# A change to a kernel

A Trainium2 kernel in raw Bass. Each change is traced through the code before it is run; then its result is given, and at the end why.

## The inputs

From the reference program:

~~~python
D_MODEL = 1024
BATCH = 1
SEQ = 1024
DEPTH = 1
MLA_HEADS = 8
MLA_NOPE = 64
MLA_ROPE = 32
MLA_V = 64
MLA_Q_RANK = 256
MLA_KV_RANK = 128
ROPE_THETA = 10000.0
DIFF_HEADS = 4
DIFF_HEAD_DIM = 64
DIFF_V = 2 * DIFF_HEAD_DIM
T5_BUCKETS = 32
T5_MAX_DIST = 128
N_EXPERTS = 32
TOP_K = 4
D_EXPERT = 1024
SWIGLU_LIMIT = 7.0
SWIGLU_ALPHA = 1.702
Q_BLOCK = 128
EXPERT_BLOCK = 128
NORM_EPS = 1e-5
NEG_INF = -1e30
OFF_KV = MLA_Q_RANK
OFF_DQ = OFF_KV + MLA_KV_RANK + MLA_ROPE
OFF_DK = OFF_DQ + DIFF_HEADS * 2 * DIFF_HEAD_DIM
OFF_DV = OFF_DK + DIFF_HEADS * 2 * DIFF_HEAD_DIM
OFF_GATE = OFF_DV + DIFF_HEADS * DIFF_V
IN_TOTAL = OFF_GATE + 2 * D_MODEL
IN_SPLITS = (OFF_KV, OFF_DQ, OFF_DK, OFF_DV, OFF_GATE)
kernel_name = "hybrid_mla_diffattn_t5_moe"
_drawn_inputs = setup_inputs
def setup_inputs(seed: int = 0) -> dict:
    key = jax.random.key(seed)
    ks = jax.random.split(key, 24)
    f32 = jnp.float32
    def nrm(k, shape, scale):
        return jax.random.normal(k, shape, f32) * scale
    mla_q_out = MLA_HEADS * (MLA_NOPE + MLA_ROPE)
    mla_kv_out = MLA_HEADS * (MLA_NOPE + MLA_V)
    x = jax.random.normal(ks[0], (BATCH, SEQ, D_MODEL), f32)
    offset = jax.random.randint(ks[1], (BATCH, 1), 0, 4096, dtype=jnp.int32)
    positions = (offset + jnp.arange(SEQ, dtype=jnp.int32)[None, :]).astype(jnp.int32)
    return {
        "x": x,
        "positions": positions,
        "norm_mix": 1.0 + nrm(ks[2], (DEPTH, D_MODEL), 0.02),
        "w_in": nrm(ks[3], (DEPTH, D_MODEL, IN_TOTAL), D_MODEL ** -0.5),
        "mla_q_norm": 1.0 + nrm(ks[4], (DEPTH, MLA_Q_RANK), 0.02),
        "w_q_b": nrm(ks[5], (DEPTH, MLA_Q_RANK, mla_q_out), MLA_Q_RANK ** -0.5),
        "mla_kv_norm": 1.0 + nrm(ks[6], (DEPTH, MLA_KV_RANK), 0.02),
        "w_kv_b": nrm(ks[7], (DEPTH, MLA_KV_RANK, mla_kv_out), MLA_KV_RANK ** -0.5),
        "diff_lambda": nrm(ks[8], (DEPTH, 4, DIFF_HEAD_DIM), 0.1),
        "diff_subln": 1.0 + nrm(ks[9], (DEPTH, DIFF_V), 0.02),
        "rel_bias": nrm(ks[10], (T5_BUCKETS, DIFF_HEADS), 0.5),
        "w_up_mla": nrm(ks[11], (DEPTH, MLA_HEADS * MLA_V, D_MODEL), (MLA_HEADS * MLA_V) ** -0.5),
        "w_up_diff": nrm(ks[12], (DEPTH, DIFF_HEADS * DIFF_V, D_MODEL), (DIFF_HEADS * DIFF_V) ** -0.5),
        "w_out": nrm(ks[13], (DEPTH, D_MODEL, D_MODEL), D_MODEL ** -0.5),
        "norm_ffn": 1.0 + nrm(ks[14], (DEPTH, D_MODEL), 0.02),
        "w_router": nrm(ks[15], (DEPTH, D_MODEL, N_EXPERTS), D_MODEL ** -0.5),
        "b_router": nrm(ks[16], (DEPTH, N_EXPERTS), 0.01),
        "w1": nrm(ks[17], (DEPTH, N_EXPERTS, D_MODEL, 2 * D_EXPERT), D_MODEL ** -0.5),
        "b1": nrm(ks[18], (DEPTH, N_EXPERTS, 2 * D_EXPERT), 0.02),
        "w2": nrm(ks[19], (DEPTH, N_EXPERTS, D_EXPERT, D_MODEL), D_EXPERT ** -0.5),
        "b2": nrm(ks[20], (DEPTH, N_EXPERTS, D_MODEL), 0.02),
        "norm_final": 1.0 + nrm(ks[21], (D_MODEL,), 0.02),
    }
def setup_inputs(seed=0):
    import zlib
    import numpy as np
    out = dict(_drawn_inputs(seed))
    spreads = {}
    factors = {'mla_q_norm': 4.626,
     'mla_kv_norm': 4.683,
     'b1': 16.43,
     'b2': 18.856,
     'norm_final': 20.755,
     'diff_subln': 16.491,
     'b_router': 3.928,
     'norm_ffn': 4.101}
    for name, (base, spread) in spreads.items():
        noise = np.random.default_rng([zlib.crc32(name.encode()), seed]).standard_normal(out[name].shape)
        drawn = base * np.exp(spread * noise) if base else spread * noise
        out[name] = __import__('jax').numpy.asarray(drawn.astype(out[name].dtype))
    for name, factor in factors.items():
        out[name] = (out[name] * factor).astype(out[name].dtype)
    return out
~~~

## The kernel

This version passes the check below. Parts that the changes do not touch are left out, as marked.

~~~python
from contextlib import ExitStack
import numpy as np
import concourse.bass as bass
from concourse import mybir
F32 = mybir.dt.float32
I32 = mybir.dt.int32
U32 = mybir.dt.uint32
ALU = mybir.AluOpType
ACT = mybir.ActivationFunctionType
AX = mybir.AxisListType.X
P = 128
SEQ = 1024
D = 1024
KT = D // P
TT = SEQ // P
HALF = 512
# ... lines 17 to 21 left out
DIFF_HEADS, DIFF_DIM, DIFF_V = 4, 64, 128
LAMBDA_INIT = 0.8 - 0.6
BUCKETS, MAX_DIST = 32, 128
MLA_SCALE = float(HEAD_QK) ** -0.5
# ... lines 26 to 32 left out
EXPERTS, TOP_K, D_EXP = 32, 4, 1024
FT = D_EXP // P
LIMIT, ALPHA = 7.0, 1.702
JOB = 256
JH = JOB // P
LIST = SEQ
# ... lines 39 to 45 stand in the diff
Y_MLA = 8192
Y_DIFF = 12288
R = 16384
# ... lines 49 to 61 left out
W_OUT, X_RES, H2, H2_T, X2 = R + 8192, 8192, 12288, 14336, R + 16384
W_ROUTER, B_ROUTER, LOGITS = 40960, 41216, 41248
# ... lines 64 to 69 stand in the diff
    exact = BUCKETS // 2
    nf = np.maximum(n, 1).astype(np.float32)
# ... lines 72 to 79 left out
class Core:
    def __init__(self, nc):
        self.nc = nc
class Dram:
    def __init__(self, a):
        self.x, self.positions, self.norm_mix, self.w_in = a["x"], a["positions"], a["norm_mix"], a["w_in"]
        self.mla_q_norm, self.w_q_b, self.mla_kv_norm, self.w_kv_b = a["mla_q_norm"], a["w_q_b"], a["mla_kv_norm"], a["w_kv_b"]
        self.diff_lambda, self.diff_subln, self.rel_bias = a["diff_lambda"], a["diff_subln"], a["rel_bias"]
        self.w_up_mla, self.w_up_diff, self.w_out = a["w_up_mla"], a["w_up_diff"], a["w_out"]
        self.norm_ffn, self.w_router, self.b_router = a["norm_ffn"], a["w_router"], a["b_router"]
        self.w1, self.b1, self.w2, self.b2, self.norm_final = a["w1"], a["b1"], a["w2"], a["b2"], a["norm_final"]
# ... lines 91 to 96 stand in the diff
    def step(self, ins):
        ins.then_inc(self.sem, 1)
        self.n += 1
        self.eng.wait_ge(self.sem, self.n)
# ... lines 101 to 105 left out
def parts(g, scope, n):
    g.parts = [scope.enter_context(g.nc.sbuf_tensor(f"parts{s}_{g.generation}", [P, 8 * SEQ], mybir.dt.float32r)) for s in range(n)]
    g.generation += 1
def setup(nc, ctx):
# ... lines 110 to 112 left out
    g.sem = lambda name: ctx.enter_context(nc.semaphore(name))
    g.banks = ctx.enter_context(nc.psum_tensor("banks", [P, 8 * HALF], F32))
    g.ident = g.sb("ident", [P, P])
    g.ones = g.sb("ones", [P, P])
    g.flip = g.sb("flip", [P, P])
    g.before = g.sb("before", [P, P])
# ... lines 119 to 123 left out
    g.gain_ffn = g.sb("gain_ffn", [P, KT])
# ... lines 125 to 131 left out
    g.job_expert, g.job_place, g.job_count = (g.sb(n, [P, JOBS + 2], I32) for n in ("job_expert", "job_place", "job_count"))
    g.entries, g.rows = g.sb("entries", [P, (JOBS + 2) * 2 * JH]), g.sb("rows", [P, 2 * JH], I32)
    g.w_in = [g.sem(f"w_in{s}") for s in range(RING_SLOTS)]
# ... lines 135 to 145 left out
def at(g, off, n):
    for tensor, start in zip(g.arena, SEGMENTS):
        if start <= off and off + n <= start + tensor.shape[1]:
            return tensor[:, off - start:off - start + n]
    raise ValueError("a region lies across segments of the arena")
def tiled(g, off, a, n):
    return at(g, off, a * n).rearrange("p (a n) -> p a n", a=a)
def bank(g, b, n=1):
    return g.banks[:, b * HALF:(b + n) * HALF]
def stage_norm(g, io):
    nc = g.nc
    x_in = g.x_in = [g.sem(f"x_in{s}") for s in range(4)]
# ... lines 158 to 163 stand in the diff
    with nc.Block() as block:
# ... lines 165 to 171 left out
        def _(pool):
            for m, v in ((g.ident, 0.0), (g.ones, 1.0), (g.flip, 0.0), (g.before, 1.0), (g.causal, 0.0), (g.eps, EPS)):
                pool.memset(m[:, :], v).then_inc(filled, 1)
            pool.wait_ge(filled, 6)
            for m, op, fill, base, step, mult in (
# ... lines 177 to 180 left out
                pool.affine_select(out=m[:, :], in_=m[:, :], compare_op=op, fill=fill, base=base,
                                   pattern=[[step, P]], channel_multiplier=mult).then_inc(shaped, 1)
            pool.wait_ge(shaped, 4)
        @block.scalar
        def _(act):
# ... lines 186 to 189 left out
            with act.Fori(0, 2) as i:
                for s in range(4):
# ... lines 192 to 195 left out
                    nc.scalar.activation(root[:, bass.ds(4 * i + s, 1)], total[:, bass.ds(4 * i + s, 1)], ACT.Sqrt,
                                         scale=1.0 / D, bias=g.eps[:, 0:1]).then_inc(norm_known, 1)
# ... lines 198 to 210 left out
        def _(dve):
# ... lines 212 to 218 left out
            for t in range(TT):
# ... lines 220 to 222 left out
                nc.vector.tensor_tensor(ht[:, :, t * P:(t + 1) * P], bank(g, 2 * (t % 2), 2).rearrange("p (k t) -> p k t", k=KT),
                                        g.gain_mix[:, :].unsqueeze(2).broadcast_to([P, KT, P]), ALU.mult).then_inc(ht_ready, 1)
            dve.wait_ge(ht_ready, TT)
def stage_latents(g, io):
# ... lines 227 to 229 left out
    projected, lat_out, lat_sq, lat_sum, lat_root, lat_done = (
# ... lines 231 to 236 stand in the diff
    ht = tiled(g, HT, KT, SEQ)
# ... lines 238 to 243 left out
    rows = g.rope
# ... lines 245 to 254 left out
    with nc.Block() as block:
# ... lines 256 to 345 left out
        def _(dve):
            chain = Chain(dve, steps)
            dve.wait_ge(rows_in, 6 * 16)
            turn = 2 * np.pi
# ... lines 350 to 454 left out
        chain = Chain(dve, g.general_steps, GENERAL_STEPS * i + first.n)
# ... lines 456 to 472 left out
        for to, step, col, n in ((0, NOPE, 0, NOPE), (2 * NOPE, ROPE, NOPE, ROPE),
                                 (2 * NOPE + 2 * ROPE, ROPE, NOPE + half, half),
                                 (2 * NOPE + 2 * ROPE + half, ROPE, NOPE, half)):
# ... lines 476 to 484 left out
        g.sem(n) for n in ("pair_projected", "qk_copied", "q_rotated", "rot_steps"))
# ... lines 486 to 863 left out
    h_hi_ready, h_lo_ready, w_hi_ready, w_lo_ready = (g.sem("merge_" + n) for n in ("h_hi", "h_lo", "w_hi", "w_lo"))
    made, gated, scaled, merged = (g.sem("merge_" + n) for n in ("made", "gated", "scaled", "merged"))
# ... lines 866 to 872 left out
    w_in = io.w_in.rearrange("(k p) n -> p k n", p=P)
# ... lines 874 to 936 left out
            def high(s, rounds):
                act.wait_ge(w_tile[s], 64 * rounds + 64)
                nc.scalar.activation(w_parts[:, s, 0], at(g, W_MERGE + 3072 * s, 2 * SEQ).rearrange("p (b k n) -> p b k n", b=2, k=KT),
                                     ACT.Copy).then_inc(w_hi_ready, 1)
# ... lines 941 to 975 left out
            def low(f, s):
                dve.wait_ge(w_hi_ready, f + 1)
                nc.vector.tensor_tensor(w_parts[:, s, 1], at(g, W_MERGE + 3072 * s, 2 * SEQ).rearrange("p (b k n) -> p b k n", b=2, k=KT),
                                        w_parts[:, s, 0], ALU.subtract).then_inc(w_lo_ready, 1)
# ... lines 980 to 999 left out
    v.earlier = tiled(g, EARLIER, TT + 1, EXPERTS)
    v.gates = tiled(g, GATES, TT, EXPERTS)
    v.expert_row = at(g, EXPERT_ROW, EXPERTS)
# ... lines 1003 to 1012 left out
def stage_out(g, io):
# ... lines 1014 to 1019 left out
    made, added, squared, rooted, normed, turned, h2t_ready, scored, biased, chosen = (
        g.sem("out_" + n) for n in ("made", "added", "squared", "rooted", "normed", "turned", "h2t_ready", "scored", "biased", "chosen"))
# ... lines 1022 to 1028 left out
    x2, chosen_by, earlier = v.x2, v.chosen, v.earlier
# ... lines 1030 to 1036 left out
    with nc.Block() as block:
# ... lines 1038 to 1143 left out
        def _(dve):
            chain = g.chain = Chain(dve, chain_s)
            def add(t):
# ... lines 1147 to 1215 left out
def stage_route(g, io):
    nc = g.nc
    counted, gates_turned, gates_out, bias_made, based = (
        g.sem("table_" + n) for n in ("counted", "gates_turned", "gates_out", "bias_made", "based"))
    bias_in, bias_turned = g.sem("table_bias_in"), g.sem("table_bias_turned")
    v = routing_views(g)
    cnt, more, upto = (at(g, EXPERT_ROW + 256 + 32 * n, EXPERTS) for n in range(3))
# ... lines 1223 to 1231 stand in the diff
            to_lists(g, io, pool, TT - 2)
            to_lists(g, io, pool, TT - 1)
            pool.wait_ge(g.listed, 16 * TK)
            pool.wait_ge(g.zeros, 16 * 2 * JH)
            first = g.entries[:, 0:2 * JH].rearrange("p (h c) -> p h c", c=2)
            pool.dma_start(first, io.lists[0:JOB, :].rearrange("(h p) c -> p h c", p=P)).then_inc(g.ent_in, 16)
            pool.wait_ge(g.ent_in, 16)
            nc.gpsimd.tensor_copy(g.rows[:, 0:JH], first.bitcast(I32)[:, :, 0]).then_inc(g.rows_known, 1)
            pool.wait_ge(g.rows_known, 1)
            gather_rows(g, io, pool, JH)
# ... lines 1242 to 1251 left out
        def _(pe):
            nc.tensor.matmul(bank(g, 1)[:, 0:EXPERTS], g.ones[:, :], v.earlier[:, TT, :], start=True, stop=True).then_inc(counted, 1)
            for t in range(TT):
                last = nc.tensor.transpose(bank(g, 4, 2)[0:EXPERTS, t * P:(t + 1) * P], v.gates[:, t, :], g.ident[:, :])
# ... lines 1256 to 1258 left out
            for t in range(TT):
# ... lines 1260 to 1265 left out
                if t == 4:
# ... lines 1267 to 1272 stand in the diff
            nc.scalar.activation(gates_t, bank(g, 4, 2)[0:EXPERTS], ACT.Copy).then_inc(gates_out, 1)
        @block.vector
        def _(dve):
            chain = g.chain
            def add_bias(t):
                dve.wait_ge(bias_made, t + 1)
# ... lines 1279 to 1285 stand in the diff
            chain.step(nc.vector.tensor_tensor(tri2, v.tri, more.unsqueeze(1).broadcast_to([P, EXPERTS, EXPERTS]), ALU.mult))
            chain.step(nc.vector.reduce_sum(upto, tri2, AX))
# ... lines 1288 to 1293 stand in the diff
            chain.step(nc.vector.reduce_sum(job_d, past2, AX))
            add_bias(1)
            chain.step(nc.vector.tensor_tensor(job_d, job_e, job_d, ALU.subtract))
# ... lines 1297 to 1310 stand in the diff
            chain.step(nc.vector.tensor_tensor(past2, past, cnt.unsqueeze(1).broadcast_to([P, EXTRA_JOBS, EXPERTS]), ALU.mult))
# ... lines 1312 to 1326 stand in the diff
def load_weights(g, io, eng, expert, slot):
    w1, w2 = weight_slots(g)
    if slot < 4:
        src = io.w1.rearrange("e (k p) n -> p e k n", p=P)
        for s in range(2):
            col = s * D_EXP + slot * 2 * P
            eng.dma_start(w1[slot][:, s].unsqueeze(1), src[:, bass.ds(expert, 1), :, col:col + 2 * P]).then_inc(g.w_in[slot], 16)
    else:
        src = io.w2.rearrange("e (k p) n -> p e k n", p=P)
# ... lines 1336 to 1341 stand in the diff
        rows = P if h < halves else FEW
        pool.indirect_dma_start(out=xg[0:rows, h, :], out_offset=None, in_=io.h2,
                                in_offset=bass.IndirectOffsetOnAxis(ap=g.rows[0:rows, h:h + 1], axis=0),
                                bounds_check=ROWS - 1, oob_is_err=True).then_inc(g.gathered, 16)
class Closing:
    def __init__(self, g):
        self.x, self.y, self.gain = tiled(g, R, TT, D), tiled(g, R + TT * D, TT, D), at(g, XG, D)
        self.total, self.root, self.inv = g.stat[:, 0:8], g.stat[:, 8:16], g.stat[:, 16:24]
        self.rows_in, self.rows_seen = g.x_in, 32
        self.stored, self.rooted, self.gain_in = g.sem("final_stored"), g.sem("final_rooted"), g.sem("final_gain")
        self.squared, self.inverted, self.normed = g.squared, g.inverted, g.normed
def stage_experts(g, io):
    nc = g.nc
    ent_in, gathered, rows_known = g.ent_in, g.gathered, g.rows_known
    scattered, x_turned, xt_dve, xt_act = (g.sem("moe_" + n) for n in ("scattered", "x_turned", "xt_dve", "xt_act"))
    yg_free = g.sem("moe_yg_free")
    made, g_ready, l_ready, s_ready, gs_ready, act_ready = (
        g.sem("moe_" + n) for n in ("made", "g_ready", "l_ready", "s_ready", "gs_ready", "act_ready"))
    y_made, yg_dve, yg_act = (g.sem("moe_" + n) for n in ("y_made", "yg_dve", "yg_act"))
    act_hi_ready, act_lo_ready, w_hi_ready, w_lo_ready, piece_used = (
        g.sem("moe_" + n) for n in ("act_hi_ready", "act_lo_ready", "w_hi_ready", "w_lo_ready", "piece_used"))
# ... lines 1363 to 1375 stand in the diff
    weight = lambda n, h: g.entries[:, bass.ds(2 * JH * n + (2 * h + 1), 1)]
    entries = io.lists.rearrange("(n h p) c -> p n h c", p=P, h=JH)
    end = Closing(g)
    with nc.Block() as block:
        @block.sync
        def _(sp):
# ... lines 1382 to 1385 left out
            total = sp.value_load(g.total[0:1, 0:1], min_val=EXPERTS, max_val=JOBS)
            with sp.Fori(1, JOBS) as n:
                with sp.If(total > n):
                    expert = sp.value_load(g.job_expert[0:1, bass.ds(n, 1)], min_val=0, max_val=EXPERTS - 1)
                    for c in range(6):
                        if c < 4:
                            sp.wait_ge(made, 8 * n + (2 * c - 6))
                        else:
                            sp.wait_ge(w_lo_ready, 8 * n + (4 * c - 20))
# ... lines 1395 to 1407 left out
        def _(pool):
# ... lines 1409 to 1415 left out
            def scatter(halves):
                for h in range(JH):
                    rows = P if h < halves else FEW
# ... lines 1419 to 1421 left out
            def by_halves(n, step):
                count = pool.value_load(g.job_count[0:1, bass.ds(n, 1)], min_val=0, max_val=SEQ)
# ... lines 1424 to 1431 left out
            with pool.Fori(0, JOBS) as n:
                with pool.If(total > n):
# ... lines 1434 to 1438 left out
                    pool.wait_ge(yg_dve, 2 * n + 4)
                    pool.wait_ge(yg_act, 2 * n + 4)
                    nc.gpsimd.tensor_copy(rows_out, ent.bitcast(I32)[:, bass.ds(n, 1), :, 0]).then_inc(rows_known, 1)
                    pool.wait_ge(rows_known, 2 * n + 3)
                    pool.sem_inc(g.carried, 1)
                    by_halves(n, scatter)
                    pool.wait_ge(scattered, 32 * n + 32)
                    pool.sem_inc(yg_free, 1)
                with pool.Else():
                    pool.nop()
            pool.wait_ge(ent_in, 16 * total + 32)
        @block.tensor
        def _(pe):
            def turn_x(halves):
                for k in range(KT):
                    for h in range(halves):
                        last = nc.tensor.transpose(bank(g, 4 + k // 2)[:, (k % 2) * JOB + h * P:(k % 2) * JOB + (h + 1) * P],
# ... lines 1456 to 1462 stand in the diff
                    pe.wait_ge(g.w_in[c], 32 * n + 32)
                    if c >= 2:
                        pe.wait_ge(act_ready, 4 * n + (c - 1))
# ... lines 1466 to 1507 stand in the diff
            with pe.Fori(0, JOBS) as n:
# ... lines 1509 to 1550 stand in the diff
            for t in range(TT):
                act.wait_ge(end.rows_in[t // 2], end.rows_seen + 32)
                nc.scalar.activation(end.y[:, t, :], end.x[:, t, :], ACT.Square, accum_out=end.total[:, t:t + 1]).then_inc(end.squared, 1)
                act.wait_ge(end.squared, TT + t + 1)
# ... lines 1555 to 1600 stand in the diff
            for t in range(TT):
                dve.wait_ge(end.rooted, t + 2)
# ... lines 1603 to 1651 left out
~~~

## The check

Each version is built for the chip and then run in the instruction-level simulator with its race detector on. The run must end, and the outputs must be finite and agree with the reference within bounds. A version can fail by a data race, a semaphore race, a deadlock, NaN or inf, wrong values, a read of memory that it has not written, or a refusal by the build. The simulator fills memory that was never written with NaN and refuses most reads of bytes that still belong to an earlier tile.

## Change 1, to the kernel above

~~~diff
--- before.py
+++ after.py
@@ -39,7 +39,7 @@
 EXTRA_JOBS = SEQ * TOP_K // JOB
 JOBS = EXPERTS + EXTRA_JOBS
 TK = TT * TOP_K
-WIDTHS = tuple(range(P, JOB + 1, 16))
+CODE, MOST = 2048, 1000
 DUMMY = SEQ
 ROWS = SEQ + JOB
 HT = 0
@@ -64,6 +64,7 @@
 CHOSEN, GATES, WEIGHTED = 41504, 42528, 42784
 PICKED, MEMBER, EARLIER, PLACE, EXPERT_ROW, ENTRY, FILL, TRI, B_IN, ZERO = (
     43008, 44032, 44288, 44576, 44832, 45280, 45344, 45856, 46880, 49952)
+ORDER = 10240
 XG, B1_T, ACT_T, XT, EG, YG = 0, 2048, 2560, 4608, 6656, 40960
 def rel_buckets():
     n = np.maximum(255 - np.arange(383), 0)
@@ -91,6 +92,9 @@
         self.rope_rows, self.bucket_rows = a["rope_rows"], a["bucket_rows"]
         self.out, self.acc, self.h2, self.lists = a["out"], a["acc"], a["h2"], a["lists"]
         self.pair_bias = a["pair_bias"]
+class Since:
+    def __init__(self, sem, count):
+        self.sem, self.count = sem, count
 class Chain:
     def __init__(self, eng, sem, base=0):
         self.eng, self.sem, self.n = eng, sem, base
@@ -158,6 +162,7 @@
     gains_in, turned, ht_ready = (g.sem(n) for n in ("gains_in", "turned", "ht_ready"))
     squared, norm_known, inverted, h_ready = g.squared, g.rooted, g.inverted, g.normed
     filled, shaped = g.sem("filled"), g.sem("shaped")
+    g.filled, g.shaped = filled, shaped
     ht = tiled(g, HT, KT, SEQ)
     xs, hs = tiled(g, X_IN, 4, D), tiled(g, H_N, 2, D)
     total, root, inv = g.stat[:, 0:8], g.stat[:, 8:16], g.stat[:, 16:24]
@@ -231,6 +236,7 @@
         g.sem(n) for n in ("projected", "lat_out", "lat_sq", "lat_sum", "lat_root", "lat_done"))
     row_made, row_out, row_moved, row_flipped, bias_made, bias_masked = (
         g.sem(n) for n in ("row_made", "row_out", "row_moved", "row_flipped", "bias_made", "bias_masked"))
+    g.row_made, g.row_out = row_made, row_out
     value_made, value_out, angles, trig, steps = (
         g.sem(n) for n in ("value_made", "value_out", "angles", "trig", "latent_steps"))
     w_v = io.w_in.rearrange("(k p) n -> p k n", p=P)
@@ -1223,9 +1229,15 @@
     tri2, past = tiled(g, CHOSEN, EXPERTS, EXPERTS), tiled(g, PICKED, EXTRA_JOBS, EXPERTS)
     past2 = tiled(g, PICKED + 512, EXTRA_JOBS, EXPERTS)
     job_e, job_d, job_n, job_w = (at(g, EXPERT_ROW + 368 + 16 * n, EXTRA_JOBS) for n in range(4))
+    used = at(g, ORDER + 416, EXTRA_JOBS)
     b1_in, b2_in = at(g, B_IN, 2 * D_EXP)[0:EXPERTS], at(g, B_IN + 2 * D_EXP, D)[0:EXPERTS]
     b1_t = tiled(g, B1_T, EXPERTS, 2 * FT)
     gates_t = at(g, ZERO, SEQ)[0:EXPERTS]
+    keyed = Since(g.row_made, 1)
+    job_id, key, code, place_f = (at(g, ORDER + 64 * n, JOBS) for n in range(4))
+    before, perm = at(g, ORDER + 256, JOBS)[0:JOBS], at(g, ORDER + 320, JOBS)[0:JOBS]
+    turn, key_of = at(g, ORDER + 384, 1)[0:JOBS], at(g, ORDER + 400, 1)[0:JOBS]
+    code_of = at(g, ORDER + 448, P)[0:JOBS]
     with nc.Block() as block:
         @block.gpsimd
         def _(pool):
@@ -1267,6 +1279,12 @@
                     for f in range(2 * FT):
                         last = nc.tensor.transpose(bank(g, 2)[:, f * EXPERTS:(f + 1) * EXPERTS], b1_in[:, f * P:(f + 1) * P], g.ident[0:EXPERTS, 0:EXPERTS])
                     last.then_inc(bias_turned, 1)
+                if t == 5:
+                    pe.wait_ge(keyed.sem, keyed.count + 1)
+                    nc.tensor.transpose(bank(g, 3)[0:JOBS, 0:P], key, g.ident[:, :])
+                    nc.tensor.transpose(bank(g, 3)[0:JOBS, P:2 * P], code, g.ident[:, :]).then_inc(counted, 1)
+            pe.wait_ge(keyed.sem, keyed.count + 2)
+            nc.tensor.matmul(bank(g, 0)[:, 0:JOBS], code_of, perm, start=True, stop=True).then_inc(counted, 1)
         @block.scalar
         def _(act):
             act.wait_ge(gates_turned, 1)
@@ -1279,7 +1297,6 @@
                 nc.vector.tensor_tensor(v.x2[:, t, :], v.x2[:, t, :], bank(g, 4 + 2 * (t % 2), 2), ALU.add).then_inc(based, 1)
             dve.wait_ge(counted, 1)
             chain.step(nc.vector.tensor_copy(cnt, bank(g, 1)[:, 0:EXPERTS]))
-            chain.step(nc.vector.tensor_copy(g.job_count[:, 0:EXPERTS], cnt))
             chain.step(nc.vector.tensor_scalar(more, cnt, float(JOB), None, ALU.is_gt))
             for j in range(2, LIST // JOB):
                 chain.step(nc.vector.scalar_tensor_tensor(out=more, in0=cnt, scalar=float(JOB * j), in1=more, op0=ALU.is_gt, op1=ALU.add))
@@ -1288,6 +1305,9 @@
             chain.step(nc.vector.tensor_scalar(g.total[:, 0:1], upto[:, EXPERTS - 1:EXPERTS], float(EXPERTS), None, ALU.add))
             add_bias(0)
             chain.step(nc.vector.tensor_copy(job_e, v.job_no))
+            chain.step(nc.vector.tensor_copy(job_id[:, 0:EXPERTS], v.expert_row))
+            chain.step(nc.vector.tensor_scalar(job_id[:, EXPERTS:JOBS], job_e, float(EXPERTS), None, ALU.add))
+            chain.step(nc.vector.tensor_scalar(used, job_e, upto[:, EXPERTS - 1:EXPERTS], None, ALU.is_lt))
             chain.step(nc.vector.tensor_tensor(past, job_e.unsqueeze(2).broadcast_to([P, EXTRA_JOBS, EXPERTS]),
                                                upto.unsqueeze(1).broadcast_to([P, EXTRA_JOBS, EXPERTS]), ALU.is_ge))
             chain.step(nc.vector.tensor_tensor(past2, past, more.unsqueeze(1).broadcast_to([P, EXTRA_JOBS, EXPERTS]), ALU.mult))
@@ -1297,14 +1317,13 @@
             chain.step(nc.vector.tensor_scalar(job_d, job_d, 1.0, None, ALU.add))
             chain.step(nc.vector.reduce_sum(job_e, past, AX))
             chain.step(nc.vector.tensor_scalar(job_e, job_e, float(EXPERTS - 1), None, ALU.min))
-            chain.step(nc.vector.tensor_copy(g.job_expert[:, 0:EXPERTS], v.expert_row))
-            chain.step(nc.vector.tensor_copy(g.job_expert[:, EXPERTS:JOBS], job_e))
             add_bias(2)
             chain.step(nc.vector.tensor_copy(job_w, job_d))
             chain.step(nc.vector.scalar_tensor_tensor(out=job_d, in0=job_e, scalar=float(LIST // JOB), in1=job_d, op0=ALU.mult, op1=ALU.add))
-            chain.step(nc.vector.tensor_scalar(g.job_place[:, EXPERTS:JOBS], job_d, float(EXPERTS * LIST // JOB - 1), None, ALU.min))
-            chain.step(nc.vector.tensor_scalar(g.job_place[:, 0:EXPERTS], v.expert_row, float(LIST // JOB), None, ALU.mult))
-            chain.step(nc.vector.memset(g.job_place[:, JOBS:], 0))
+            chain.step(nc.vector.tensor_scalar(place_f[:, EXPERTS:JOBS], job_d, float(EXPERTS * LIST // JOB - 1), None, ALU.min))
+            chain.step(nc.vector.tensor_scalar(place_f[:, 0:EXPERTS], v.expert_row, float(LIST // JOB), None, ALU.mult))
+            for table in (g.job_expert, g.job_place, g.job_count):
+                chain.step(nc.vector.memset(table[:, JOBS:], 0))
             add_bias(3)
             chain.step(nc.vector.tensor_tensor(past, v.expert_row.unsqueeze(1).broadcast_to([P, EXTRA_JOBS, EXPERTS]),
                                                job_e.unsqueeze(2).broadcast_to([P, EXTRA_JOBS, EXPERTS]), ALU.is_equal))
@@ -1312,15 +1331,34 @@
             chain.step(nc.vector.reduce_sum(job_n, past2, AX))
             add_bias(4)
             chain.step(nc.vector.scalar_tensor_tensor(out=job_n, in0=job_w, scalar=-float(JOB), in1=job_n, op0=ALU.mult, op1=ALU.add))
-            chain.step(nc.vector.tensor_scalar(g.job_count[:, EXPERTS:JOBS], job_n, 0.0, None, ALU.max))
-            chain.step(nc.vector.memset(g.job_count[:, JOBS:], 0))
+            chain.step(nc.vector.tensor_scalar(job_n, job_n, 0.0, float(MOST), ALU.max, ALU.min))
+            chain.step(nc.vector.tensor_scalar(code[:, 0:EXPERTS], cnt, float(MOST), None, ALU.min))
+            chain.step(nc.vector.tensor_tensor(code[:, EXPERTS:JOBS], job_n, used, ALU.mult))
+            chain.step(nc.vector.tensor_scalar(code[:, 0:1], code[:, 0:1], float(P + 1), None, ALU.max))
+            chain.step(nc.vector.scalar_tensor_tensor(out=key, in0=code, scalar=64.0, in1=job_id, op0=ALU.mult, op1=ALU.subtract))
+            chain.step(nc.vector.tensor_scalar(key[:, 0:1], key[:, 0:1], float(64 * 2 * SEQ), None, ALU.add))
+            nc.vector.scalar_tensor_tensor(out=code, in0=place_f, scalar=float(CODE), in1=code, op0=ALU.mult, op1=ALU.add).then_inc(keyed.sem, 1)
+            dve.wait_ge(keyed.sem, keyed.count + 1)
             add_bias(5)
             dve.wait_ge(bias_turned, 1)
             src = bank(g, 2)[:, :].rearrange("p (f e) -> p e f", e=EXPERTS)
             chain.step(nc.vector.tensor_copy(b1_t[:, :, 0:FT], src[:, :, 0:FT]))
             chain.step(nc.vector.tensor_scalar(b1_t[:, :, FT:], src[:, :, FT:], 1.0, None, ALU.add))
+            dve.wait_ge(counted, 2)
+            chain.step(nc.vector.tensor_copy(key_of, bank(g, 3)[0:JOBS, 0:1]))
+            chain.step(nc.vector.tensor_copy(code_of, bank(g, 3)[0:JOBS, P:2 * P]))
+            chain.step(nc.vector.tensor_scalar(before, key[0:JOBS], key_of, None, ALU.is_gt))
+            chain.step(nc.vector.reduce_sum(turn, before, AX))
+            nc.vector.tensor_scalar(perm, job_id[0:JOBS], turn, None, ALU.is_equal).then_inc(keyed.sem, 1)
             add_bias(6)
             add_bias(7)
+            dve.wait_ge(counted, 3)
+            chain.step(nc.vector.tensor_copy(code, bank(g, 0)[:, 0:JOBS]))
+            chain.step(nc.vector.tensor_scalar(g.job_place[:, 0:JOBS], code, 1.0 / CODE, -0.5 * MOST / CODE, ALU.mult, ALU.add))
+            chain.step(nc.vector.tensor_scalar(g.job_expert[:, 0:JOBS], code, 1.0 / (CODE * LIST // JOB),
+                                               -0.5 * (1 - 1.0 * (CODE - MOST) * JOB / (CODE * LIST)), ALU.mult, ALU.add))
+            chain.step(nc.vector.tensor_copy(place_f, g.job_place[:, 0:JOBS]))
+            chain.step(nc.vector.scalar_tensor_tensor(out=g.job_count[:, 0:JOBS], in0=place_f, scalar=-float(CODE), in1=code, op0=ALU.mult, op1=ALU.add))
 def weight_slots(g):
     return ([at(g, R + c * RING_SLOT, RING_SLOT).rearrange("p (s k n) -> p s k n", s=2, k=KT) for c in range(4)],
             [tiled(g, R + (4 + c) * RING_SLOT, FT, HALF) for c in range(2)])
@@ -1336,6 +1374,8 @@
         col = (slot - 4) * HALF
         eng.dma_start(w2[slot - 4].unsqueeze(1), src[:, bass.ds(expert, 1), :, col:col + HALF]).then_inc(g.w_in[slot], 16)
 FEW = 16
+W1_PIECES, W2_PIECES = 16, 8
+USES = W1_PIECES // 2 + W2_PIECES - 2
 def gather_rows(g, io, pool, halves):
     xg = tiled(g, XG, JH, D)
     for h in range(JH):
@@ -1363,13 +1403,16 @@
     w1, w2 = weight_slots(g)
     xg, yg = tiled(g, XG, JH, D), tiled(g, YG, JH, D)
     xt, act_t = tiled(g, XT, KT, JOB), tiled(g, ACT_T, FT, JOB)
-    glu, sig, lin = at(g, EG, HALF), at(g, EG + HALF, HALF), at(g, EG + 2 * HALF, HALF)
-    act_hi, act_lo = (g.parts[0][:, s * FT * JOB:(s + 1) * FT * JOB].rearrange("p (f t) -> p f t", f=FT) for s in range(2))
+    glu, sig, lin = (tiled(g, EG + n * HALF, 2, JOB) for n in range(3))
+    act_hi, act_lo, x_hi, x_lo = (g.parts[0][:, n * KT * JOB:(n + 1) * KT * JOB].rearrange("p (k t) -> p k t", k=KT) for n in range(4))
     PIECE = 2 * HALF
-    piece_at = [g.parts[0][:, 2 * FT * JOB + 2 * PIECE * s:2 * FT * JOB + 2 * PIECE * (s + 1)] for s in range(2)] + [
-        g.parts[1][:, 2 * PIECE * s:2 * PIECE * (s + 1)] for s in range(4)]
-    pieces = [piece_at[q % 6].rearrange("p (s f n) -> p s f n", s=2, f=2) for q in range(8)]
+    slots = [g.parts[1][:, 2 * PIECE * s:2 * PIECE * (s + 1)] for s in range(4)]
+    narrow_slots = slots + [g.parts[0][:, (2 + n) * KT * JOB:(3 + n) * KT * JOB] for n in range(2)]
+    first_part = [slots[p % 4].rearrange("p (s k n) -> p s k n", s=2, k=KT) for p in range(W1_PIECES)]
+    first_of = lambda p: w1[p // 4][:, p // 2 % 2, :, p % 2 * P:(p % 2 + 1) * P]
+    second_part = lambda q, wide: (slots[q % 4] if wide else narrow_slots[q % 6]).rearrange("p (s f n) -> p s f n", s=2, f=2)
     piece_of = lambda q: w2[q // 4][:, 2 * (q % 4):2 * (q % 4) + 2, :]
+    v_hi_ready, v_lo_ready, slot_used = Since(g.filled, 6), Since(g.shaped, 4), Since(g.row_out, 1)
     ent = g.entries[:, :].rearrange("p (n h c) -> p n h c", h=JH, c=2)
     b1_t = tiled(g, B1_T, EXPERTS, 2 * FT)
     rows_in, rows_out = (g.rows[:, JH * s:JH * (s + 1)] for s in range(2))
@@ -1456,7 +1499,24 @@
                                                    xg[:, h, k * P:(k + 1) * P], g.ident[:, :])
                     if k % 2 == 1:
                         last.then_inc(x_turned, 1)
-            def job(n, width, next_count):
+            def first_narrow(n, c, s):
+                for a in range(2):
+                    for k in range(KT):
+                        last = nc.tensor.matmul(bank(g, 2 * (c % 2) + s)[:, a * JOB:a * JOB + P], w1[c][:, s, k, a * P:(a + 1) * P],
+                                                xt[:, k, 0:P], start=(k == 0), stop=(k == KT - 1))
+                last.then_inc(made, 1)
+            def first_wide(n, c, s):
+                for a in range(2):
+                    p = 4 * c + 2 * s + a
+                    pe.wait_ge(v_lo_ready.sem, W1_PIECES * n + (v_lo_ready.count + p + 1))
+                    for k in range(KT):
+                        for y, x in ((0, x_hi), (0, x_lo), (1, x_hi)):
+                            last = nc.tensor.matmul(bank(g, 2 * (c % 2) + s)[:, a * JOB:(a + 1) * JOB], first_part[p][:, y, k, :], x[:, k, :],
+                                                    start=(k == 0 and y == 0 and x is x_hi), stop=(k == KT - 1 and y == 1))
+                    if a == 0:
+                        last.then_inc(slot_used.sem, 1)
+                last.then_inc(made, 1)
+            def job(n, wide, next_count):
                 pe.wait_ge(xt_dve, 2 * n + 2)
                 pe.wait_ge(xt_act, 4 * n + 4)
                 for c in range(4):
@@ -1466,42 +1526,34 @@
                     for s in range(2):
                         if c < 2:
                             pe.wait_ge((yg_dve, yg_act)[s], 2 * n + (c + 1))
-                        for a in range(2):
-                            for k in range(KT):
-                                last = nc.tensor.matmul(bank(g, 2 * (c % 2) + s)[:, a * JOB:a * JOB + width], w1[c][:, s, k, a * P:(a + 1) * P],
-                                                        xt[:, k, 0:width], start=(k == 0), stop=(k == KT - 1))
-                        last.then_inc(made, 1)
+                        (first_wide if wide else first_narrow)(n, c, s)
                 pe.wait_ge(gathered, 32 * n + 64)
                 with pe.If(next_count > P):
                     turn_x(2)
                 with pe.Else():
                     turn_x(1)
-                halves = 1 if width <= P else 2
+                halves = 2 if wide else 1
+                if wide:
+                    pe.sem_inc(piece_used, 2)
                 pe.wait_ge(act_lo_ready, 4 * n + 3)
                 for c in range(2):
-                    for h in range(halves):
-                        rows = slice(h * P, (h + 1) * P)
-                        for q in range(4 * c, 4 * c + 4):
-                            if h == 0:
-                                pe.wait_ge(w_lo_ready, 8 * n + (q + 1))
-                            if c == 0 and h == 0 and q == 3:
-                                pe.wait_ge(act_lo_ready, 4 * n + 4)
+                    for q in range(4 * c, 4 * c + 4):
+                        pe.wait_ge(w_lo_ready, 8 * n + (q + 1))
+                        if q == 3:
+                            pe.wait_ge(act_lo_ready, 4 * n + 4)
+                        for h in range(halves):
+                            rows = slice(h * P, (h + 1) * P)
                             for a in range(2):
                                 f = 2 * (q % 4) + a
                                 for x, y in ((act_hi, 0), (act_hi, 1), (act_lo, 0)):
-                                    last = nc.tensor.matmul(bank(g, 2 * h + c), x[:, f, rows], pieces[q][:, y, a, :],
+                                    last = nc.tensor.matmul(bank(g, 2 * h + c), x[:, f, rows], second_part(q, wide)[:, y, a, :],
                                                             start=(f == 0 and x is act_hi and y == 0), stop=(f == FT - 1 and x is act_lo))
-                            if q < 2 and h == halves - 1:
+                            if q % 4 == 3:
+                                last.then_inc(y_made, 3 - halves)
+                            elif wide and h == 1:
+                                last.then_inc(slot_used.sem, 1)
+                            elif not wide and q < 2:
                                 last.then_inc(piece_used, 1)
-                        last.then_inc(y_made, 3 - halves)
-            def by_count(n, widths, count, next_count):
-                if len(widths) == 1:
-                    job(n, widths[0], next_count)
-                    return
-                with pe.If(count > widths[0]):
-                    by_count(n, widths[1:], count, next_count)
-                with pe.Else():
-                    job(n, widths[0], next_count)
             pe.wait_ge(gathered, 32)
             turn_x(2)
             total = pe.value_load(g.total[0:1, 0:1], min_val=EXPERTS, max_val=JOBS)
@@ -1509,42 +1561,110 @@
                 with pe.If(total > n):
                     count = pe.value_load(g.job_count[0:1, bass.ds(n, 1)], min_val=0, max_val=SEQ)
                     next_count = pe.value_load(g.job_count[0:1, bass.ds(n + 1, 1)], min_val=0, max_val=SEQ)
-                    by_count(n, WIDTHS, count, next_count)
+                    with pe.If(count > P):
+                        job(n, True, next_count)
+                    with pe.Else():
+                        job(n, False, next_count)
                 with pe.Else():
                     pe.nop()
+        def first_free(eng, n, p):
+            if p % 2 == 0:
+                eng.wait_ge(slot_used.sem, USES * n + (slot_used.count + p // 2 + 1))
+            else:
+                eng.wait_ge(made, 8 * n + (p + 1) // 2)
+        def second_free(eng, n, q):
+            if q % 4 < 3:
+                eng.wait_ge(slot_used.sem, USES * n + (slot_used.count + W1_PIECES // 2 + 3 * (q // 4) + q % 4 + 1))
+            else:
+                eng.wait_ge(y_made, 4 * n + (2 * (q // 4) + 2))
         @block.scalar
         def _(act):
-            def take_x(n):
+            def take_x(n, wide):
+                if wide:
+                    for k in range(KT):
+                        if k % 2 == 0:
+                            act.wait_ge(x_turned, 4 * n + (k // 2 + 1))
+                        last = nc.scalar.activation(x_hi[:, k, :], bank(g, 4 + k // 2)[:, (k % 2) * JOB:(k % 2 + 1) * JOB], ACT.Copy,
+                                                    scale=g.gain_ffn[:, k:k + 1])
+                        if k % 2 == 1:
+                            last.then_inc(xt_act, 1)
+                    return
                 for k in range(KT // 2, KT):
                     if k % 2 == 0:
                         act.wait_ge(x_turned, 4 * n + k // 2 + 1)
-                    nc.scalar.activation(xt[:, k, :], bank(g, 4 + k // 2)[:, (k % 2) * JOB:(k % 2 + 1) * JOB], ACT.Copy,
+                    nc.scalar.activation(xt[:, k, 0:P], bank(g, 4 + k // 2)[:, (k % 2) * JOB:(k % 2) * JOB + P], ACT.Copy,
                                          scale=g.gain_ffn[:, k:k + 1]).then_inc(xt_act, 1)
-            def high(n, q):
+            def high(n, q, wide):
                 if q % 4 == 0:
                     act.wait_ge(g.w_in[4 + q // 4], 16 * n + 16)
-                nc.scalar.activation(pieces[q][:, 0], piece_of(q), ACT.Copy).then_inc(w_hi_ready, 1)
+                if wide and q < 4:
+                    first_free(act, n, W1_PIECES + q - 4)
+                if wide and q >= 4:
+                    second_free(act, n, q - 4)
+                if not wide and q >= 6:
+                    act.wait_ge(piece_used, 2 * n + (q - 5))
+                nc.scalar.activation(second_part(q, wide)[:, 0], piece_of(q), ACT.Copy).then_inc(w_hi_ready, 1)
+            def first_high(n, p):
+                if p % 4 == 0:
+                    act.wait_ge(g.w_in[p // 4], 32 * n + 32)
+                if p >= 4:
+                    first_free(act, n, p - 4)
+                nc.scalar.activation(first_part[p][:, 0], first_of(p), ACT.Copy).then_inc(v_hi_ready.sem, 1)
+            def job(n, wide, next_count):
+                def split(i):
+                    if i < W1_PIECES:
+                        first_high(n, i)
+                    else:
+                        high(n, i - W1_PIECES, True)
+                w = JOB if wide else P
+                if wide:
+                    first_high(n, 3)
+                for c in range(4):
+                    if wide:
+                        for i in range(4, 7):
+                            split(4 * c + i)
+                    act.wait_ge(g_ready, 8 * n + 2 * c + 2)
+                    nc.scalar.activation(sig[:, :, 0:w], glu[:, :, 0:w], ACT.Sigmoid, scale=ALPHA).then_inc(s_ready, 1)
+                    if wide:
+                        split(4 * c + 7)
+                    act.wait_ge(act_ready, 4 * n + (c + 1))
+                    nc.scalar.activation(act_hi[:, 2 * c:2 * c + 2, 0:w], act_t[:, 2 * c:2 * c + 2, 0:w], ACT.Copy).then_inc(act_hi_ready, 1)
+                    if not wide and c < 3:
+                        high(n, 2 * c, False)
+                        high(n, 2 * c + 1, False)
+                if wide:
+                    with act.If(next_count > P):
+                        take_x(n + 1, True)
+                    with act.Else():
+                        take_x(n + 1, False)
+                else:
+                    take_x(n + 1, False)
+                for q in range(4 if wide else 6, 8):
+                    high(n, q, wide)
+                if wide:
+                    with act.If(next_count > P):
+                        for p in range(3):
+                            second_free(act, n, p + 4)
+                            first_high(n + 1, p)
+                    with act.Else():
+                        act.nop()
+                act.wait_ge(yg_free, n + 1)
+                for h in range(2 if wide else 1):
+                    act.wait_ge(y_made, 4 * n + (3 + h if wide else 4))
+                    nc.scalar.activation(yg[:, h, HALF:], bank(g, 2 * h + 1), ACT.Copy, scale=weight(n, h)).then_inc(yg_act, 1 if wide else 2)
             act.sem_inc(yg_act, 2)
-            take_x(0)
+            take_x(0, True)
+            for p in range(3):
+                first_high(0, p)
             total = act.value_load(g.total[0:1, 0:1], min_val=EXPERTS, max_val=JOBS)
             with act.Fori(0, JOBS) as n:
                 with act.If(total > n):
-                    for c in range(4):
-                        act.wait_ge(g_ready, 8 * n + 2 * c + 2)
-                        nc.scalar.activation(sig, glu, ACT.Sigmoid, scale=ALPHA).then_inc(s_ready, 1)
-                        act.wait_ge(act_ready, 4 * n + (c + 1))
-                        nc.scalar.activation(act_hi[:, 2 * c:2 * c + 2, :], act_t[:, 2 * c:2 * c + 2, :], ACT.Copy).then_inc(act_hi_ready, 1)
-                        if c < 3:
-                            high(n, 2 * c)
-                            high(n, 2 * c + 1)
-                    take_x(n + 1)
-                    for q in (6, 7):
-                        act.wait_ge(piece_used, 2 * n + (q - 5))
-                        high(n, q)
-                    act.wait_ge(yg_free, n + 1)
-                    for h in range(JH):
-                        act.wait_ge(y_made, 4 * n + (3 + h))
-                        nc.scalar.activation(yg[:, h, HALF:], bank(g, 2 * h + 1), ACT.Copy, scale=weight(n, h)).then_inc(yg_act, 1)
+                    count = act.value_load(g.job_count[0:1, bass.ds(n, 1)], min_val=0, max_val=SEQ)
+                    next_count = act.value_load(g.job_count[0:1, bass.ds(n + 1, 1)], min_val=0, max_val=SEQ)
+                    with act.If(count > P):
+                        job(n, True, next_count)
+                    with act.Else():
+                        job(n, False, next_count)
                 with act.Else():
                     act.nop()
             nc.scalar.activation(g.stat[:, 24:25], g.eps[:, 0:1], ACT.Sqrt).then_inc(end.rooted, 1)
@@ -1555,46 +1675,93 @@
                 nc.scalar.activation(end.root[:, t:t + 1], end.total[:, t:t + 1], ACT.Sqrt, scale=1.0 / D, bias=g.eps[:, 0:1]).then_inc(end.rooted, 1)
         @block.vector
         def _(dve):
-            def take_x(n):
+            def take_x(n, wide):
+                if wide:
+                    for k in range(KT):
+                        if k % 2 == 0:
+                            dve.wait_ge(xt_act, 4 * n + (k // 2 + 1))
+                        last = nc.vector.scalar_tensor_tensor(out=x_lo[:, k, :], in0=bank(g, 4 + k // 2)[:, (k % 2) * JOB:(k % 2 + 1) * JOB],
+                                                              scalar=g.gain_ffn[:, k:k + 1], in1=x_hi[:, k, :], op0=ALU.mult, op1=ALU.subtract)
+                        if k % 4 == 3:
+                            last.then_inc(xt_dve, 1)
+                    return
                 for b in range(2):
                     dve.wait_ge(x_turned, 4 * n + b + 1)
-                    nc.vector.tensor_tensor(xt[:, 2 * b:2 * b + 2, :], bank(g, 4 + b).rearrange("p (k t) -> p k t", k=2),
-                                            g.gain_ffn[:, 2 * b:2 * b + 2].unsqueeze(2).broadcast_to([P, 2, JOB]), ALU.mult).then_inc(xt_dve, 1)
-            def low(n, q):
+                    nc.vector.tensor_tensor(xt[:, 2 * b:2 * b + 2, 0:P], bank(g, 4 + b).rearrange("p (k t) -> p k t", k=2)[:, :, 0:P],
+                                            g.gain_ffn[:, 2 * b:2 * b + 2].unsqueeze(2).broadcast_to([P, 2, P]), ALU.mult).then_inc(xt_dve, 1)
+            def low(n, q, wide):
                 dve.wait_ge(w_hi_ready, 8 * n + (q + 1))
-                nc.vector.tensor_tensor(pieces[q][:, 1], piece_of(q), pieces[q][:, 0], ALU.subtract).then_inc(w_lo_ready, 1)
+                part = second_part(q, wide)
+                nc.vector.tensor_tensor(part[:, 1], piece_of(q), part[:, 0], ALU.subtract).then_inc(w_lo_ready, 1)
+            def first_low(n, p):
+                dve.wait_ge(v_hi_ready.sem, W1_PIECES * n + (v_hi_ready.count + p + 1))
+                nc.vector.tensor_tensor(first_part[p][:, 1], first_of(p), first_part[p][:, 0], ALU.subtract).then_inc(v_lo_ready.sem, 1)
+            def job(n, wide, next_count, expert):
+                def split(i):
+                    if i < W1_PIECES:
+                        first_low(n, i)
+                    else:
+                        low(n, i - W1_PIECES, True)
+                w = JOB if wide else P
+                if wide:
+                    first_low(n, 3)
+                for c in range(4):
+                    if wide:
+                        for i in range(4, 7):
+                            split(4 * c + i)
+                    for s, (dst, ready, limit) in enumerate(((glu, g_ready, LIMIT), (lin, l_ready, LIMIT + 1.0))):
+                        dve.wait_ge(made, 8 * n + 2 * c + s + 1)
+                        for a in range(2):
+                            nc.vector.tensor_scalar(dst[:, a, 0:w], bank(g, 2 * (c % 2) + s)[:, a * JOB:a * JOB + w],
+                                                    b1_t[:, bass.ds(expert, 1), s * FT + 2 * c + a], limit, ALU.add, ALU.min).then_inc(ready, 1)
+                    dve.wait_ge(s_ready, 4 * n + c + 1)
+                    dve.wait_ge(g_ready, 8 * n + 2 * c + 2)
+                    nc.vector.tensor_tensor(sig[:, :, 0:w], glu[:, :, 0:w], sig[:, :, 0:w], ALU.mult).then_inc(gs_ready, 1)
+                    dve.wait_ge(gs_ready, 4 * n + c + 1)
+                    dve.wait_ge(l_ready, 8 * n + 2 * c + 2)
+                    nc.vector.scalar_tensor_tensor(out=act_t[:, 2 * c:2 * c + 2, 0:w], in0=lin[:, :, 0:w], scalar=1.0 - LIMIT, in1=sig[:, :, 0:w],
+                                                   op0=ALU.max, op1=ALU.mult).then_inc(act_ready, 1)
+                    if wide:
+                        split(4 * c + 7)
+                    dve.wait_ge(act_hi_ready, 4 * n + c + 1)
+                    nc.vector.tensor_tensor(act_lo[:, 2 * c:2 * c + 2, 0:w], act_t[:, 2 * c:2 * c + 2, 0:w], act_hi[:, 2 * c:2 * c + 2, 0:w],
+                                            ALU.subtract).then_inc(act_lo_ready, 1)
+                    if not wide and c < 3:
+                        low(n, 2 * c, False)
+                        low(n, 2 * c + 1, False)
+                if wide:
+                    with dve.If(next_count > P):
+                        take_x(n + 1, True)
+                    with dve.Else():
+                        take_x(n + 1, False)
+                else:
+                    take_x(n + 1, False)
+                for q in range(4 if wide else 6, 8):
+                    low(n, q, wide)
+                dve.wait_ge(yg_free, n + 1)
+                for h in range(2 if wide else 1):
+                    dve.wait_ge(y_made, 4 * n + (1 + h if wide else 2))
+                    nc.vector.tensor_scalar(yg[:, h, 0:HALF], bank(g, 2 * h), weight(n, h), None, ALU.mult).then_inc(yg_dve, 1 if wide else 2)
+                if wide:
+                    with dve.If(next_count > P):
+                        for p in range(3):
+                            first_low(n + 1, p)
+                    with dve.Else():
+                        dve.nop()
             dve.sem_inc(yg_dve, 2)
-            take_x(0)
+            take_x(0, True)
+            for p in range(3):
+                first_low(0, p)
             total = dve.value_load(g.total[0:1, 0:1], min_val=EXPERTS, max_val=JOBS)
             with dve.Fori(0, JOBS) as n:
                 with dve.If(total > n):
                     expert = dve.value_load(g.job_expert[0:1, bass.ds(n, 1)], min_val=0, max_val=EXPERTS - 1)
-                    for c in range(4):
-                        for s, (dst, ready, limit) in enumerate(((glu, g_ready, LIMIT), (lin, l_ready, LIMIT + 1.0))):
-                            dve.wait_ge(made, 8 * n + 2 * c + s + 1)
-                            for a in range(2):
-                                nc.vector.tensor_scalar(dst[:, a * JOB:(a + 1) * JOB], bank(g, 2 * (c % 2) + s)[:, a * JOB:(a + 1) * JOB],
-                                                        b1_t[:, bass.ds(expert, 1), s * FT + 2 * c + a], limit, ALU.add, ALU.min).then_inc(ready, 1)
-                        dve.wait_ge(s_ready, 4 * n + c + 1)
-                        dve.wait_ge(g_ready, 8 * n + 2 * c + 2)
-                        nc.vector.tensor_tensor(sig, glu, sig, ALU.mult).then_inc(gs_ready, 1)
-                        dve.wait_ge(gs_ready, 4 * n + c + 1)
-                        dve.wait_ge(l_ready, 8 * n + 2 * c + 2)
-                        nc.vector.scalar_tensor_tensor(out=at(g, ACT_T + 2 * c * JOB, 2 * JOB), in0=lin, scalar=1.0 - LIMIT, in1=sig,
-                                                       op0=ALU.max, op1=ALU.mult).then_inc(act_ready, 1)
-                        dve.wait_ge(act_hi_ready, 4 * n + c + 1)
-                        nc.vector.tensor_tensor(act_lo[:, 2 * c:2 * c + 2, :], act_t[:, 2 * c:2 * c + 2, :], act_hi[:, 2 * c:2 * c + 2, :],
-                                                ALU.subtract).then_inc(act_lo_ready, 1)
-                        if c < 3:
-                            low(n, 2 * c)
-                            low(n, 2 * c + 1)
-                    take_x(n + 1)
-                    low(n, 6)
-                    low(n, 7)
-                    dve.wait_ge(yg_free, n + 1)
-                    for h in range(JH):
-                        dve.wait_ge(y_made, 4 * n + (1 + h))
-                        nc.vector.tensor_scalar(yg[:, h, 0:HALF], bank(g, 2 * h), weight(n, h), None, ALU.mult).then_inc(yg_dve, 1)
+                    count = dve.value_load(g.job_count[0:1, bass.ds(n, 1)], min_val=0, max_val=SEQ)
+                    next_count = dve.value_load(g.job_count[0:1, bass.ds(n + 1, 1)], min_val=0, max_val=SEQ)
+                    with dve.If(count > P):
+                        job(n, True, next_count, expert)
+                    with dve.Else():
+                        job(n, False, next_count, expert)
                 with dve.Else():
                     dve.nop()
             dve.wait_ge(end.gain_in, 16)
~~~

### Trace

1. Hunks in order.
- `WIDTHS` goes; `CODE, MOST = 2048, 1000` and `ORDER = 10240` come in.
- `Since` wraps old semaphores with a base count: `filled` 6, `shaped` 4, `row_made` 1, `row_out` 1.
- Route stage: scratch at `ORDER`, transposes into bank 3, a matmul into bank 0, `counted` going to 3, and `keyed` getting two more. The three job tables are now written sorted.
- Experts stage, memory: `x_hi`/`x_lo` in `g.parts[0]`, four slots in `g.parts[1]`, six narrow slots.
- PE: `first_narrow`, `first_wide`, and a second product with loop order c, q, h instead of c, h, q.
- Scalar and vector: wide and narrow `job`, split helpers, new `take_x`.

2. Does the `ORDER` scratch overlap itself? The offsets are job_id 0..48, key 64..112, code 128..176, place_f 192..240, before 256..304, perm 320..368, turn 384, key_of 400, used 416..432, code_of 448..576. They are disjoint. Whether 10240..10816 is otherwise dead rests on left-out lines; `X_RES` starts at 8192 and `H2` at 12288.

3. Is the sort right? All partitions hold the same row. `before[j,i] = key[i] > key[j]`, `turn[j]` is its row sum, and `perm[j,m] = (m == turn[j])`. `code_of.T @ perm` therefore puts the code of the m-th job in column m. Keys `64*code - id` are distinct, since id is at most 47. Job 0 gets +131072 against at most 64000 elsewhere, so it stays first. Unused extras have code 0 and the largest ids, so they come last, even behind an empty expert.

4. Decoding: code is at most 127*2048+1000 = 261096, below 2^24. The place expression is place plus [-0.244, 0.244]. The expert expression has `1 - 1048*256/(2048*1024)` = 0.872, so it is expert ± 0.436. Rounding to nearest recovers both; the Trainium skill does not say which way the conversion rounds, so a small doubt stays. The count is then `code - 2048*place`, exact.

5. Can the route stage lock? PE at t=5 needs `keyed` +1, which DVE gives after `add_bias(4)`. DVE waits `counted` 2 before `add_bias(6)`, and PE gives that at t=5. PE then needs `keyed` +2, given before `add_bias(6)`. DVE waits `counted` 3 after `add_bias(7)`. There is no cycle on the printed lines. Overwriting `code` from bank 0 follows `counted` 2, so the transpose has read it.

6. Job 0 is wide because `code[:, 0:1]` is raised to 129. First trips through the four slots: p=0..2 are split before the loop and p=3 at the job's start. p=4 waits `slot_used` base+1 (PE done with p=0), p=5 waits `made` 1, p=6 waits `slot_used` base+2 (p=2). `made` 2 needs only p=3, already split, so DVE reaches its bias adds. p=7 waits `made` 2. This advances. The last ones: q=0 waits `first_free(12)`, `slot_used` base+7; q=1 waits `made` 7; q=2 waits base+8; q=3 waits `made` 8. `USES` = 8+8-2 = 14, and PE gives 8 in the first product plus three per c in the second, which is 14.

7. Narrow aliasing: narrow slots 4 and 5 are `x_hi` and `x_lo`. Counts are sorted downward after job 0, so no wide job follows a narrow one, and the last wide job's x reads end with its `made` count before a narrow job writes there. That closes.

8. Question: does the reordered second product still find its PSUM banks free? Output goes to `bank(g, 2 * h + c)`. For c=0, h=1 that is bank 2. The first product at c=3, s=0 also uses `bank(g, 2 * (c % 2) + s)` = bank 2, and DVE reads it after `made` 8n+7 into `glu`.

9. PE's waits before the first write to bank 2 in the second product, n=0: `gathered` 64, `act_lo_ready` 3, `w_lo_ready` 1. Then q=0, h=0 sends six matmuls to bank 0, and q=0, h=1 sends one with `start=True` to bank 2. The wait `act_lo_ready` 4 stands at `if q == 3`, three pieces later. In the code before, all of h=0, q=3 included with that wait, preceded h=1, so bank 2 was already drained. The new order drops that cover.

10. Could `act_lo_ready` 3 or `w_lo_ready` 1 imply the DVE read anyway? DVE at c=2 ends with the third `act_lo_ready`. At c=3 it first runs `split(16)`, `split(17)`, `split(18)`, which are `low(0,0)`, `low(0,1)`, `low(0,2)`. `low(0,0)` gives `w_lo_ready` 1. Only afterwards comes `dve.wait_ge(made, 7)` and the two `tensor_scalar` reads of bank 2. Both PE waits are thus met by DVE instructions earlier than the reads. Even the q=1 and q=2 waits are met before them.

11. Does another engine close it? Scalar's `high(0,0..2)` waits on PE's own counts (`slot_used`, `made`), not on DVE's c=3 reads. `turn_x` writes banks 4 to 7 and its printed lines wait for nothing. `gathered` 64 comes from the pool's gather for the next job; some of those lines are left out, but on the printed lines its consumer data are `xg` and rows, not bank 2. `piece_used` is incremented by PE itself. Nothing printed orders the DVE read before the PE write.

12. Effect: the PE matmul can replace the gate values of f=6,7 before they are read. The Trainium skill says TensorE writing while VectorE reads one bank and quadrant is a PSUM collision, with no arbitration. Bank 3 (c=1, h=1) is safe, since q=3 has waited for count 4 by then; bank 0 is safe through count 3.

13. Remaining places: narrow jobs touch only banks 0 and 1 in the second product, covered by count 3. `yg_dve` and `yg_act` rise by 2 per job either way, as do the `y_made` totals (4 per job: two of +2, or four of... see next step).

14. Correction on `y_made`: wide gives `3 - halves` = 1 at q=3 and q=7 for each h, four in all; narrow gives 2 twice. Both total 4, and the waits 3+h, 1+h, 4 and 2 fit.

15. Weighing: the route stage and the slot counts hold on the printed lines. The unordered write to bank 2 occurs in job 0, on every input, since job 0 is forced wide. Wrong values would be its consequence, while the race detector would meet the access first. The forecast is a data race on PSUM bank 2 between the second product at q=0, h=1 and DVE's read of the c=3 gate.

Verdict before the run: it fails with a data race (chance of passing: 6 in 100).

### Result

The version failed with a data race.

~~~text
PsumBankConflict: PSUM bank conflict (core 0): PE WRITE(banks) and the earlier DVE READ(banks) both use PSUM bank 2, partitions 0-31, and nothing orders them: the earlier instruction is DVE instruction #1026 and engine PE is only synchronized with DVE instructions through #1022.
Prior Instruction I-9971 : DVE TensorScalarPtr out=[dt.float32@arena0_0_set+6912:[[8192, 128], [1, 256]]] in=[dt.float32@banks_set+1280:[[4096, 128], [1, 256]], dt.float32@arena0_0_set:R[DVE_tmp_9976][[8192, 128], [16, 1]], 7] op0=AluOpType.add reverse0=False op1=AluOpType.min reverse1=False apply_transpose=False is_tensor_scalar_addr=False is_scalar_tensor_tensor=False is_tensor_tensor_scan=False negate_second_output=False  update:S[moe_g_ready]++1
Current Instruction I-8936 :  PE Matmult out=[dt.float32@banks_set+1024:[[4096, 128], [1, 512]]] in=[dt.float32r@parts1_5_set:[[8192, 128], [1, 512]], dt.float32r@parts0_5_set+128:[[8192, 128], [1, 128]]] start_tensor_calc=True stop_tensor_calc=False tile_size=(128, 128) tile_position=(0, 0) 
~~~

## Trying a fix

Steps 9 and 10 found this. The PE write at `banks` +1024 is q=0, h=1; DVE #1026 reads +1280 into +6912, the a=1 half of `glu`. PE knows DVE only through #1022. The repair can make PE wait for `g_ready` 8n+8 before bank 2.

~~~diff
--- before.py
+++ after.py
@@ -1543,4 +1543,6 @@
                             pe.wait_ge(act_lo_ready, 4 * n + 4)
                         for h in range(halves):
+                            if q == 0 and h == 1:
+                                pe.wait_ge(g_ready, 8 * n + 8)
                             rows = slice(h * P, (h + 1) * P)
                             for a in range(2):
~~~

`g_ready` rises twice per c, so 8n+8 is reached by the a=1 read that the message names. That read needs only `made` and the first three w2 pieces, which the first product's counts release, so no cycle arises. Bank 3 remains covered by `act_lo_ready` 4n+4. The main risk is a second fault hidden behind this early stop: slot reuse, the sorted tables' rounding, or the left-out pool lines. Chance of passing: 82 in 100.

The patched version passed the check.

The pass confirms that the missing order at bank 2 was the fault, and the check found no second fault behind it; the patched version was not run on a chip. The patch cures it: the wait on `g_ready` ends exactly when both halves of the c=3 gate have been read. It gives up part of the overlap, since PE holds the wide job's later matmuls, q=1 and q=2 for h=0 included, behind those reads.

## Why change 1 failed

The rule is that one PSUM bank and quadrant belongs to one engine at a time, so a new write must be ordered after the earlier reader. It stands in the message and on the Trainium skill's PSUM page, by which a chip does not arbitrate: overlap gives an error and wrong reads, and a PE write that comes first replaces the gate. Before the change, all of h=0, with its wait for count 4, preceded h=1.

The trace in hindsight. The forecast was right. Steps 8 to 10 decided it and hold: the shared bank, the wait for count 4 only at q=3, and `low(0,0)` ahead of the gate reads. Recounted: `USES` is 14, and `y_made` rises by 4 per job. Step 2 left the scratch's neighbours to unseen lines, step 4 left the conversion's rounding open, and step 11 leaned partly on a gather not fully printed. The message settles step 11. The patched version keeps the scratch and the decoding, so its simulator pass supports both there; the chip's rounding stays open.

To carry over. When a loop over output halves is moved inside a loop over weight pieces, list for each PSUM bank its first new write and check that some wait still orders it after that bank's earlier reader on another engine.
